# A change to a kernel

A Trainium2 kernel in Tile. Each change is traced through the code before it is run; then its result is given, and at the end why.

## The reference

~~~python
import numpy as np
def setup_inputs():
    B, S, N, D = (16, 4096, 2048, 512)
    return {'x': np.random.randn(B, S, D).astype(np.float32), 'indices': np.sort(np.stack([np.random.choice(S, N, replace=False) for _ in range(B)]), axis=1).astype(np.int64), 'w': np.random.randn(D, D).astype(np.float32)}
def reference(x, indices, w):
    B, S, D = x.shape
    N = indices.shape[1]
    b_idx = np.arange(B)[:, None]
    gathered = x[b_idx, indices, :].copy()
    cs = np.cumsum(gathered, axis=1)
    return np.matmul(cs, w).astype(np.float32)
import numpy as _np_drawn
_drawn = setup_inputs
def setup_inputs():
    _np_drawn.random.seed(137565180)
    return _drawn()
~~~

## The kernel

This version passes the check below.

~~~python
from contextlib import ExitStack
import concourse.bass as bass
import concourse.tile as tile
from concourse import bass_utils, mybir
from concourse.masks import make_identity
from concourse._compat import with_exitstack
P = 128
FP32 = mybir.dt.float32
FP16 = mybir.dt.float16
U32 = mybir.dt.uint32
@with_exitstack
def kernel_body(
    ctx: ExitStack,
    tc: tile.TileContext,
    x: bass.AP,
    indices: bass.AP,
    w: bass.AP,
    out: bass.AP,
):
    nc = tc.nc
    B, S, D = x.shape
    N = indices.shape[1]
    R = 2
    Q = P // R
    DC = D // P
    NT = N // P
    T = B * NT
    FIRST = 2
    AHEAD = 44
    assert D == 512 and N % (R * P) == 0 and T % P == 0
    x_flat = x.rearrange("b s d -> (b s) d")
    const = ctx.enter_context(tc.tile_pool(name="const", bufs=1))
    gp = ctx.enter_context(tc.tile_pool(name="gp", bufs=AHEAD + 4))
    csp = ctx.enter_context(tc.tile_pool(name="csp", bufs=5))
    outp = ctx.enter_context(tc.tile_pool(name="outp", bufs=10))
    psA = ctx.enter_context(tc.tile_pool(name="psA", bufs=3, space=bass.MemoryType.PSUM))
    psB = ctx.enter_context(tc.tile_pool(name="psB", bufs=5, space=bass.MemoryType.PSUM))
    ctx.enter_context(tc.manual_schedule())
    idx_first = const.tile([P, FIRST, 2], U32)
    with nc.allow_non_contiguous_dma(reason="a few indices, one per partition"):
        nc.sync.dma_start(
            out=idx_first[:],
            in_=indices[0, 0 : FIRST * P].bitcast(U32).rearrange("(t p w) -> p t w", p=P, w=2),
        )
    KI = T // P
    idx_rows = indices.bitcast(U32).rearrange("b (t q) -> (b t) q", q=2 * P)
    idx64 = const.tile([P, KI, 2 * P], U32)
    for k in range(KI):
        nc.sync.dma_start(out=idx64[:, k, :], in_=idx_rows[k * P : (k + 1) * P, :])
    w32 = const.tile([P, DC, D], FP32)
    nc.sync.dma_start(out=w32[:], in_=w.rearrange("(c p) d -> p c d", p=P))
    ut = const.tile([P, R, Q], FP16)
    nc.gpsimd.memset(ut[:], 1.0)
    nc.gpsimd.affine_select(
        out=ut[:],
        in_=ut[:],
        compare_op=mybir.AluOpType.is_ge,
        fill=0.0,
        base=0,
        pattern=[[1, R], [R, Q]],
        channel_multiplier=-1,
    )
    ident = const.tile([P, P], FP32)
    make_identity(nc, ident[:])
    idxf = const.tile([P, KI, P], FP32)
    idxg = const.tile([P, KI, P], U32)
    w16 = const.tile([P, DC, D], FP16)
    g16s, cst, obs = {}, {}, {}
    def gather(t):
        g16s[t] = gp.tile([P, D], FP16, name="g16")
        ap = idx_first[:, t, 0:1] if t < FIRST else idxg[:, t // P, t % P : t % P + 1]
        nc.gpsimd.indirect_dma_start(
            out=g16s[t][:],
            out_offset=None,
            in_=x_flat,
            in_offset=bass.IndirectOffsetOnAxis(ap=ap, axis=0),
            element_offset=(t // NT) * S * D,
        )
    def cumsum_tile(t):
        g, r = divmod(t, R)
        if r == 0:
            cst[g] = csp.tile([P, DC, R, P], FP16, name="csT")
        csT = cst[g]
        g16 = g16s.pop(t)
        pa = psA.tile([P, DC, R, Q], FP32, name="pa")
        for c in range(DC):
            nc.tensor.matmul(
                out=pa[:, c],
                lhsT=g16[:, c * P : (c + 1) * P],
                rhs=ut[:],
                start=(c == 0),
                stop=(c == DC - 1),
            )
        dst = csT[:, :, :, r * Q : (r + 1) * Q]
        if t % NT == 0:
            nc.vector.tensor_copy(out=dst, in_=pa[:])
            return
        if r == 0:
            last = cst[g - 1][:, :, R - 1, P - 1 : P]
        else:
            last = csT[:, :, R - 1, r * Q - 1 : r * Q]
        nc.vector.tensor_tensor(
            out=dst,
            in0=pa[:],
            in1=last.unsqueeze(2).broadcast_to([P, DC, R, Q]),
            op=mybir.AluOpType.add,
        )
    def project_tile(t):
        g, r = divmod(t, R)
        if r == 0:
            obs[g] = outp.tile([P, R, D], FP32, name="ob")
        csT = cst[g]
        pb = psB.tile([P, D], FP32, name="pb")
        for c in range(DC):
            nc.tensor.matmul(
                out=pb[:],
                lhsT=csT[:, c, r, :],
                rhs=w16[:, c, :],
                start=(c == 0),
                stop=(c == DC - 1),
            )
        nc.scalar.copy(out=obs[g][:, r, :], in_=pb[:])
        if r == R - 1:
            b, h = divmod(g, NT // R)
            dst = out[b, h * R * P : (h + 1) * R * P, :].rearrange("(p j) d -> p j d", j=R)
            nc.sync.dma_start(out=dst, in_=obs.pop(g)[:])
    for t in range(FIRST):
        gather(t)
    for k in range(KI):
        nc.vector.tensor_copy(out=idxf[:, k, :], in_=idx64[:, k, 0::2])
        idx_ps = psB.tile([P, P], FP32, name="idx_ps", tag="pb")
        nc.tensor.transpose(out=idx_ps[:], in_=idxf[:, k, :], identity=ident[:])
        nc.vector.tensor_copy(out=idxg[:, k, :], in_=idx_ps[:])
    for t in range(FIRST, AHEAD):
        gather(t)
    nc.scalar.copy(out=w16[:], in_=w32[:])
    LAG = R
    for t in range(T + LAG):
        if t + AHEAD < T:
            gather(t + AHEAD)
        if t < T:
            cumsum_tile(t)
        if t >= LAG:
            project_tile(t - LAG)
_INS = ['x', 'indices', 'w']
_OUTS = [((16, 2048, 512), 'float32')]
def kernel(**inputs):
    import numpy as _np
    import concourse.bacc as _bacc
    import concourse.tile as _tile
    from concourse import mybir as _mybir
    from concourse.bass_utils import run_bass_kernel_spmd as _run
    nc = _bacc.Bacc("TRN2", target_bir_lowering=False, num_devices=1)
    arrays, args = {}, []
    for name in _INS:
        a = _np.ascontiguousarray(inputs[name])
        if a.dtype.kind in "iu":
            a = a.astype(_np.int64)
        arrays[f"in_{name}_dram"] = a
        args.append(nc.dram_tensor(f"in_{name}_dram", a.shape, _mybir.dt.from_np(a.dtype), kind="ExternalInput").ap())
    for i, (shape, dtype) in enumerate(_OUTS):
        dt = _mybir.dt.from_np(_np.dtype(dtype))
        args.append(nc.dram_tensor(f"out_{i}_dram", shape, dt, kind="ExternalOutput").ap())
    with _tile.TileContext(nc) as tc:
        kernel_body(tc, *args)
    r = _run(nc, [arrays], core_ids=[0])
    got = tuple(r.results[0][f"out_{i}_dram"] for i in range(len(_OUTS)))
    return got[0]
~~~

## The check

Each version is built for the chip and then run in the instruction-level simulator with its race detector on. The run must end, and the outputs must be finite and agree with the reference within bounds. A version can fail by a data race, a semaphore race, a deadlock, NaN or inf, wrong values, a read of memory that it has not written, or a refusal by the build. The simulator fills memory that was never written with NaN and refuses most reads of bytes that still belong to an earlier tile. Tile gives a tile its slot at its first write; tiles of one tag take their slots in the order in which the code first writes them, while other ready work may be reordered; a deadlock over slots is found when the kernel is built.

## Change 1, to the kernel above

~~~diff
--- before.py
+++ after.py
@@ -2,12 +2,19 @@
 import concourse.bass as bass
 import concourse.tile as tile
 from concourse import bass_utils, mybir
-from concourse.masks import make_identity
 from concourse._compat import with_exitstack
 P = 128
 FP32 = mybir.dt.float32
 FP16 = mybir.dt.float16
 U32 = mybir.dt.uint32
+class Lane:
+    def __init__(self, eng):
+        self.eng = eng
+        self.seen = {}
+    def need(self, sem, value):
+        if value > 0 and self.seen.get(sem.num, 0) < value:
+            self.eng.wait_ge(sem, value)
+            self.seen[sem.num] = value
 @with_exitstack
 def kernel_body(
     ctx: ExitStack,
@@ -25,31 +32,151 @@
     DC = D // P
     NT = N // P
     T = B * NT
-    FIRST = 2
-    AHEAD = 44
+    G = T // R
+    GB = NT // R
+    KI = T // P
+    FIRST = R
+    NG = 16
+    NH = 3
+    NA = 4
+    NB = 2
+    NC = 4
+    NO = 8
+    AH = 2
     assert D == 512 and N % (R * P) == 0 and T % P == 0
     x_flat = x.rearrange("b s d -> (b s) d")
     const = ctx.enter_context(tc.tile_pool(name="const", bufs=1))
-    gp = ctx.enter_context(tc.tile_pool(name="gp", bufs=AHEAD + 4))
-    csp = ctx.enter_context(tc.tile_pool(name="csp", bufs=5))
-    outp = ctx.enter_context(tc.tile_pool(name="outp", bufs=10))
-    psA = ctx.enter_context(tc.tile_pool(name="psA", bufs=3, space=bass.MemoryType.PSUM))
-    psB = ctx.enter_context(tc.tile_pool(name="psB", bufs=5, space=bass.MemoryType.PSUM))
-    ctx.enter_context(tc.manual_schedule())
+    ps = ctx.enter_context(tc.tile_pool(name="ps", bufs=1, space=bass.MemoryType.PSUM))
     idx_first = const.tile([P, FIRST, 2], U32)
+    idx64 = const.tile([P, KI, 2 * P], U32)
+    idxf = const.tile([P, KI, P], FP32)
+    idxg = const.tile([P, KI, P], U32)
+    w32 = const.tile([P, DC, D], FP32)
+    w16 = const.tile([P, DC, D], FP16)
+    ut = const.tile([P, R, Q], FP16)
+    ident = const.tile([P, P], FP32)
+    g32 = [const.tile([P, R, D], FP32, name=f"g32_{i}") for i in range(NG // R)]
+    g16 = [const.tile([P, R, D], FP16, name=f"g16_{i}") for i in range(NH)]
+    cst = [const.tile([P, DC, R, P], FP16, name=f"cst{i}") for i in range(NC)]
+    ob = [const.tile([P, R, D], FP32, name=f"ob{i}") for i in range(NO)]
+    pa = [ps.tile([P, DC, R, Q], FP32, name=f"pa{i}") for i in range(NA)]
+    pb = [ps.tile([P, R, D], FP32, name=f"pb{i}") for i in range(NB)]
+    ctx.enter_context(tc.tile_critical(no_gpsimd_drain=False))
+    def sem(name):
+        return tc.alloc_semaphore(name)
+    s_first, s_w, s_ut, s_wc, s_if, s_pt, s_prep = (
+        sem(f"s_{n}") for n in ("first", "w", "ut", "wc", "if", "pt", "prep")
+    )
+    s_idx = [sem(f"s_idx{k}") for k in range(KI)]
+    s_g = [sem(f"s_g{i}") for i in range(NG)]
+    s_o = [sem(f"s_o{i}") for i in range(NO)]
+    s_c = sem("s_c")
+    s_a = sem("s_a")
+    s_d = sem("s_d")
+    s_b = sem("s_b")
+    s_e = sem("s_e")
+    pool, pe, dve, act, sp = (
+        Lane(e) for e in (nc.gpsimd, nc.tensor, nc.vector, nc.scalar, nc.sync)
+    )
+    def gather(t):
+        g, r = divmod(t, R)
+        pool.need(s_c, g + 1 - NG // R)
+        if t < FIRST:
+            pool.need(s_first, 16)
+            ap = idx_first[:, t, 0:1]
+        else:
+            pool.need(s_prep, t // P + 1)
+            ap = idxg[:, t // P, t % P : t % P + 1]
+        nc.gpsimd.indirect_dma_start(
+            out=g32[g % (NG // R)][:, r, :],
+            out_offset=None,
+            in_=x_flat,
+            in_offset=bass.IndirectOffsetOnAxis(ap=ap, axis=0),
+            element_offset=(t // NT) * S * D,
+        ).then_inc(s_g[t % NG], 16)
+    def cast(g):
+        for t in range(R * g, R * g + R):
+            act.need(s_g[t % NG], 16 * (t // NG + 1))
+        act.need(s_a, R * (g - NH + 1))
+        nc.scalar.copy(out=g16[g % NH][:], in_=g32[g % (NG // R)][:]).then_inc(s_c, 1)
+    def sums(t):
+        g, r = divmod(t, R)
+        pe.need(s_c, g + 1)
+        pe.need(s_ut, 2)
+        pe.need(s_d, t - NA + 1)
+        for c in range(DC):
+            mm = nc.tensor.matmul(
+                out=pa[t % NA][:, c],
+                lhsT=g16[g % NH][:, r, c * P : (c + 1) * P],
+                rhs=ut[:],
+                start=(c == 0),
+                stop=(c == DC - 1),
+            )
+        mm.then_inc(s_a, 1)
+    def carry(t):
+        g, r = divmod(t, R)
+        dve.need(s_b, R * (g - NC + 1))
+        dve.need(s_a, t + 1)
+        dst = cst[g % NC][:, :, :, r * Q : (r + 1) * Q]
+        if t % NT == 0:
+            nc.vector.tensor_copy(out=dst, in_=pa[t % NA][:]).then_inc(s_d, 1)
+            return
+        e = (r - 1) % R
+        last = cst[(t - 1) // R % NC][:, :, R - 1, e * Q + Q - 1 : e * Q + Q]
+        dve.need(s_d, t)
+        nc.vector.tensor_tensor(
+            out=dst,
+            in0=pa[t % NA][:],
+            in1=last.unsqueeze(2).broadcast_to([P, DC, R, Q]),
+            op=mybir.AluOpType.add,
+        ).then_inc(s_d, 1)
+    def project(g, j):
+        pe.need(s_wc, 1)
+        pe.need(s_d, R * (g + 1))
+        pe.need(s_e, g - NB + 1)
+        for c in range(DC):
+            mm = nc.tensor.matmul(
+                out=pb[g % NB][:, j],
+                lhsT=cst[g % NC][:, c, j, :],
+                rhs=w16[:, c, :],
+                start=(c == 0),
+                stop=(c == DC - 1),
+            )
+        mm.then_inc(s_b, 1)
+    def drain(g):
+        act.need(s_o[g % NO], 16 * (g // NO))
+        act.need(s_b, R * (g + 1))
+        nc.scalar.copy(out=ob[g % NO][:], in_=pb[g % NB][:]).then_inc(s_e, 1)
+    def store(g):
+        b, h = divmod(g, GB)
+        dst = out[b, h * R * P : (h + 1) * R * P, :].rearrange("(p j) d -> p j d", j=R)
+        sp.need(s_e, g + 1)
+        nc.sync.dma_start(out=dst, in_=ob[g % NO][:]).then_inc(s_o[g % NO], 16)
     with nc.allow_non_contiguous_dma(reason="a few indices, one per partition"):
         nc.sync.dma_start(
             out=idx_first[:],
             in_=indices[0, 0 : FIRST * P].bitcast(U32).rearrange("(t p w) -> p t w", p=P, w=2),
-        )
-    KI = T // P
+        ).then_inc(s_first, 16)
     idx_rows = indices.bitcast(U32).rearrange("b (t q) -> (b t) q", q=2 * P)
-    idx64 = const.tile([P, KI, 2 * P], U32)
-    for k in range(KI):
-        nc.sync.dma_start(out=idx64[:, k, :], in_=idx_rows[k * P : (k + 1) * P, :])
-    w32 = const.tile([P, DC, D], FP32)
-    nc.sync.dma_start(out=w32[:], in_=w.rearrange("(c p) d -> p c d", p=P))
-    ut = const.tile([P, R, Q], FP16)
+    for k in range(KI):
+        nc.sync.dma_start(
+            out=idx64[:, k, :], in_=idx_rows[k * P : (k + 1) * P, :]
+        ).then_inc(s_idx[k], 16)
+    nc.sync.dma_start(out=w32[:], in_=w.rearrange("(c p) d -> p c d", p=P)).then_inc(s_w, 16)
+    for g in range(G):
+        store(g)
+    for g in range(G - NO, G):
+        sp.need(s_o[g % NO], 16 * (g // NO + 1))
+    nc.gpsimd.memset(ident[:], 1.0)
+    nc.gpsimd.affine_select(
+        out=ident[:],
+        in_=ident[:],
+        compare_op=mybir.AluOpType.is_equal,
+        fill=0.0,
+        base=0,
+        pattern=[[-1, P]],
+        channel_multiplier=1,
+    ).then_inc(s_ut, 1)
     nc.gpsimd.memset(ut[:], 1.0)
     nc.gpsimd.affine_select(
         out=ut[:],
@@ -59,89 +186,41 @@
         base=0,
         pattern=[[1, R], [R, Q]],
         channel_multiplier=-1,
-    )
-    ident = const.tile([P, P], FP32)
-    make_identity(nc, ident[:])
-    idxf = const.tile([P, KI, P], FP32)
-    idxg = const.tile([P, KI, P], U32)
-    w16 = const.tile([P, DC, D], FP16)
-    g16s, cst, obs = {}, {}, {}
-    def gather(t):
-        g16s[t] = gp.tile([P, D], FP16, name="g16")
-        ap = idx_first[:, t, 0:1] if t < FIRST else idxg[:, t // P, t % P : t % P + 1]
-        nc.gpsimd.indirect_dma_start(
-            out=g16s[t][:],
-            out_offset=None,
-            in_=x_flat,
-            in_offset=bass.IndirectOffsetOnAxis(ap=ap, axis=0),
-            element_offset=(t // NT) * S * D,
-        )
-    def cumsum_tile(t):
-        g, r = divmod(t, R)
-        if r == 0:
-            cst[g] = csp.tile([P, DC, R, P], FP16, name="csT")
-        csT = cst[g]
-        g16 = g16s.pop(t)
-        pa = psA.tile([P, DC, R, Q], FP32, name="pa")
-        for c in range(DC):
-            nc.tensor.matmul(
-                out=pa[:, c],
-                lhsT=g16[:, c * P : (c + 1) * P],
-                rhs=ut[:],
-                start=(c == 0),
-                stop=(c == DC - 1),
-            )
-        dst = csT[:, :, :, r * Q : (r + 1) * Q]
-        if t % NT == 0:
-            nc.vector.tensor_copy(out=dst, in_=pa[:])
-            return
-        if r == 0:
-            last = cst[g - 1][:, :, R - 1, P - 1 : P]
-        else:
-            last = csT[:, :, R - 1, r * Q - 1 : r * Q]
-        nc.vector.tensor_tensor(
-            out=dst,
-            in0=pa[:],
-            in1=last.unsqueeze(2).broadcast_to([P, DC, R, Q]),
-            op=mybir.AluOpType.add,
-        )
-    def project_tile(t):
-        g, r = divmod(t, R)
-        if r == 0:
-            obs[g] = outp.tile([P, R, D], FP32, name="ob")
-        csT = cst[g]
-        pb = psB.tile([P, D], FP32, name="pb")
-        for c in range(DC):
-            nc.tensor.matmul(
-                out=pb[:],
-                lhsT=csT[:, c, r, :],
-                rhs=w16[:, c, :],
-                start=(c == 0),
-                stop=(c == DC - 1),
-            )
-        nc.scalar.copy(out=obs[g][:, r, :], in_=pb[:])
-        if r == R - 1:
-            b, h = divmod(g, NT // R)
-            dst = out[b, h * R * P : (h + 1) * R * P, :].rearrange("(p j) d -> p j d", j=R)
-            nc.sync.dma_start(out=dst, in_=obs.pop(g)[:])
-    for t in range(FIRST):
+    ).then_inc(s_ut, 1)
+    for t in range(T):
         gather(t)
     for k in range(KI):
-        nc.vector.tensor_copy(out=idxf[:, k, :], in_=idx64[:, k, 0::2])
-        idx_ps = psB.tile([P, P], FP32, name="idx_ps", tag="pb")
-        nc.tensor.transpose(out=idx_ps[:], in_=idxf[:, k, :], identity=ident[:])
-        nc.vector.tensor_copy(out=idxg[:, k, :], in_=idx_ps[:])
-    for t in range(FIRST, AHEAD):
-        gather(t)
-    nc.scalar.copy(out=w16[:], in_=w32[:])
-    LAG = R
-    for t in range(T + LAG):
-        if t + AHEAD < T:
-            gather(t + AHEAD)
-        if t < T:
-            cumsum_tile(t)
-        if t >= LAG:
-            project_tile(t - LAG)
+        dve.need(s_idx[k], 16)
+        nc.vector.tensor_copy(out=idxf[:, k, :], in_=idx64[:, k, 0::2]).then_inc(s_if, 1)
+    for k in range(KI):
+        pe.need(s_ut, 1)
+        pe.need(s_if, k + 1)
+        nc.tensor.transpose(
+            out=pb[k % NB][:, 0, :P], in_=idxf[:, k, :], identity=ident[:]
+        ).then_inc(s_pt, 1)
+    for k in range(KI):
+        dve.need(s_pt, k + 1)
+        nc.vector.tensor_copy(out=idxg[:, k, :], in_=pb[k % NB][:, 0, :P]).then_inc(s_prep, 1)
+    for t in range(T):
+        carry(t)
+    for t in range(R * AH):
+        sums(t)
+    pe.need(s_prep, KI)
+    for g in range(G):
+        for j in range(R):
+            t = R * (g + AH) + j
+            if t < T:
+                sums(t)
+            project(g, j)
+    cast(0)
+    act.need(s_w, 16)
+    nc.scalar.copy(out=w16[:], in_=w32[:]).then_inc(s_wc, 1)
+    for g in range(1, AH + 1):
+        cast(g)
+    for g in range(G):
+        if g + AH + 1 < G:
+            cast(g + AH + 1)
+        drain(g)
 _INS = ['x', 'indices', 'w']
 _OUTS = [((16, 2048, 512), 'float32')]
 def kernel(**inputs):
~~~

### Trace

1. The hunks, in order.
- Hunk 1 drops `make_identity` and adds `Lane.need`, which emits `wait_ge` only for a positive value above the last one that engine waited for.
- Hunk 2 replaces the rotating pools with fixed rings: `g32` (8), `g16` (3), `cst` (4), `ob` (8), PSUM `pa` (4), `pb` (2, now [P,2,512]). Everything runs in `tile_critical` with 38 hand-managed semaphores. Gathers land in fp32 and ScalarE casts them. It also holds the SP stream and a hand-built `ident`.
- Hunk 3 removes the old helpers and emits the Pool, DVE, PE and ACT streams. Tile's automatic waits go with the removed code.

2. Constants and space. NT=16, T=256, G=128, GB=8, KI=2. Each `pa` is 4·2·64·4 = 2048 B, one bank; each `pb` is 4096 B, two banks. The total 4+4 = 8 banks is 16384 B, exactly the limit. SBUF per partition: `g32` 32 KiB, `g16` 6, `cst` 8, `ob` 32, constants about 17; roughly 95 KiB against about 208.

3. Pool neighbours: can `affine_select(out=ident[:], in_=ident[:])` read before `memset(ident[:], 1.0)` has landed? No semaphore stands between them, nor between the pair on `ut`. The Trainium skill, GPSIMD Engine Reference, warns that consecutive Pool instructions are no barrier between cores. It also states that core k serves partitions 16k..16k+15 of every instruction and starts the next one once it has finished its share of the previous one. Both instructions cover partitions 0–127 with no partition shift, so each core reads only what it wrote itself. The hazard described needs a different core as writer, and here the per-core order applies. This pair rests on that order alone.

4. `ident` and `s_ut`. `pattern=[[-1, P]]` with `channel_multiplier=1` gives p−j; `is_equal` keeps 1.0 on the diagonal and fills 0 elsewhere. Could `pe.need(s_ut, 1)` be met by the `ut` increment? Both increments come from the Pool queue, which is strict FIFO per core. An instruction completes only when all eight cores are done, so `ident` completes first. `sums` waits for 2, which covers both.

5. Index path. `idx64[:, k]` is loaded with its own `s_idx[k]`; DVE waits 16, copies to `idxf`, increments `s_if`. Transpose k waits `s_if ≥ k+1` and writes `pb[0]` or `pb[1]`, which are different banks. DVE reads after `s_pt ≥ k+1`. `project(0,0)` overwrites that bank of `pb[0]`; `pe.need(s_prep, KI)` precedes the loop and orders it after both reads. Gathers 0–1 wait `s_first`, 2–127 wait `s_prep ≥ 1`, 128–255 wait `s_prep ≥ 2`.

6. Gathers and `s_g`: can two DMAs in flight fill one count? Gather 16 (g=8) shares `s_g[0]` and `g32[0]` with gather 0 and waits `s_c ≥ 1`. That is cast(0), which had waited `s_g[0] ≥ 16` and `s_g[1] ≥ 16`. Gather 101 (g=50) waits `s_c ≥ 43`, cast(42), the reader of tiles 84–85 in slot 2. Gather 255 waits 120, cast(119), slot 7. cast(127) waits `s_g[14]` and `s_g[15]` ≥ 256, sixteen DMAs each. One DMA per semaphore is in flight at a time.

7. `g16`. cast(3) rewrites slot 0 after `s_a ≥ 2`, sums 0–1. cast(127) rewrites slot 1 after `s_a ≥ 250`, sums through 249, group 124. `sums(t)` reads after `s_c ≥ g+1`. The `w16` copy increments `s_wc`, so `s_c` counts casts only.

8. `pa`. sums(4) reuses `pa[0]` after `s_d ≥ 1`, carry(0); sums(255) waits 252, carry(251), slot 3. The four matmuls write disjoint 128-column ranges of one bank with `start` on the first only. The Trainium skill, PSUM — Partial Sum Buffer, gives this as a working idiom, since later writes find their bits clear and overwrite. The increment sits on the last matmul, and matmuls complete in program order. `carry` waits `s_a ≥ t+1`.

9. `cst` and `last`. For r=1, e=0 gives column 63 of the same group; for r=0, e=1 gives column 127 of group g−1. Both match the old indices. The DVE read-after-write is covered by `dve.need(s_d, t)`. The `t % NT == 0` branch skips that wait: does carry(16) overwrite `cst[0]` columns 0:64 too early? Their readers are project(4,·) and carry(9) at column 63. `s_b ≥ 10` covers project(4,1), which had waited `s_d ≥ 10`, so carry(9) is finished. Column 127 of that slot is read by carry(10) and rewritten by carry(17), behind `s_d ≥ 17`.

10. `pb`, `ob`, output. project(g,j) writes one bank, 512 fp32, after `s_d ≥ 2g+2` and `s_e ≥ g−1`, which is drain(g−2) on the same slot. drain(g) reads both banks after `s_b ≥ 2g+2`. drain(8) waits `s_o[0] ≥ 16`, store(0); drain(127) waits `s_o[7] ≥ 240`. store(8) increments `s_o[0]` only after `s_e ≥ 9`, hence after that wait. The tail waits 256 on all eight. Row mapping `(p j)` pairs with `cst[:, c, j, :]` as in the reference order: row 2p+j.

11. Is there a cycle? Start: gathers 0–1, cast(0), transposes, `s_prep`, gathers 2–15, casts 1–2, sums 0–3. In PE trip g, sums(2g+4) needs cast(g+2), issued in ACT trip g−1 behind drain(g−2), which needs PE trip g−2. That cast needs `s_a ≥ 2g`, and PE has produced 2g+4. sums(2g+5) and project(g,0) need `s_d ≥ 2g+2`; carry(2g+1) needs `s_a ≥ 2g+2` and `s_b ≥ 2g−6`, both earlier. At g=0, cast(3) needs `s_a ≥ 2` from the prologue. At g=124 cast(127) is issued, and PE uses it at g=125. SP blocks at store(0) only after issuing all loads. Every wait points backwards.

12. Operands and values. The gather is now fp32 to fp32 from GpSimd. The ScalarE cast is SBUF to SBUF and rounds to the fp16 that the DMA produced before. PSUM is written only by TensorE in fp32, and `tensor_tensor` has one PSUM input. The arithmetic chain is unchanged.

13. Weighing. No cross-engine access lacks a wait, and no count is ambiguous or unreachable. The riskiest new access is the read `in_=ident[:]` (and `in_=ut[:]`) straight after its `memset`. It has no semaphore and is closed only by the identical full-partition operands and the per-core order of step 3. If the race detector demands an explicit wait there, a data race would be the first failure. The next riskiest, project(0,0) over the transpose bank, is closed by `pe.need(s_prep, KI)`. The forecast is a pass, with a data race as the main alternative.

Verdict before the run: it passes the check (chance of passing: 56 in 100).

### Result

The version failed with a data race.

~~~text
RaceCondition: Single-core race (core 0)
READ(ident_68) without proper synchronization with prior op WRITE(ident_68) which is Pool instruction #5, but this READ is only synchronized with Pool instructions through #4.
Prior Instruction I-368 :  PL Memset out=[dt.float32@ident_68_set:[[128, 128], [1, 128]]] mode=Const constant=1065353216 
Current Instruction I-369 :  PL TensorScalarAffineSelect out=[dt.float32@ident_68_set:[[128, 128], [1, 128]]] in=[R[Pool_zero], dt.float32@ident_68_set:[[128, 128], [1, 128]]] base=0 pattern=[[-1, 128]] channel_multiplier=1 compare_op=AluOpType.is_equal fill_value=nan  update:S[s_ut]++1
~~~

## Trying a fix

The message names `ident_68`: I-368, the Pool `Memset`, is Pool instruction #5, while I-369, the `TensorScalarAffineSelect` that reads it and updates `s_ut`, is synchronized only through #4. The change replaced `make_identity` and Tile's automatic waits with `nc.gpsimd.memset(ident[:], 1.0)` directly followed by `affine_select` inside `tile_critical`. Step 3 accepted per-core order as enough, but the check requires a completion wait even for identical partitions. Only the selects increment `s_ut`, so nothing signals either memset before its own select. The `ut` pair repeats the slip. The repair signals each memset's completion and makes Pool wait before its select. A separate semaphore leaves the meanings of `s_ut` counts 1 and 2 intact for PE.

~~~diff
--- before.py
+++ after.py
@@ -71,4 +71,5 @@
     s_g = [sem(f"s_g{i}") for i in range(NG)]
     s_o = [sem(f"s_o{i}") for i in range(NO)]
+    s_ms = sem("s_ms")
     s_c = sem("s_c")
     s_a = sem("s_a")
@@ -168,5 +169,6 @@
     for g in range(G - NO, G):
         sp.need(s_o[g % NO], 16 * (g // NO + 1))
-    nc.gpsimd.memset(ident[:], 1.0)
+    nc.gpsimd.memset(ident[:], 1.0).then_inc(s_ms, 1)
+    pool.need(s_ms, 1)
     nc.gpsimd.affine_select(
         out=ident[:],
@@ -178,5 +180,6 @@
         channel_multiplier=1,
     ).then_inc(s_ut, 1)
-    nc.gpsimd.memset(ut[:], 1.0)
+    nc.gpsimd.memset(ut[:], 1.0).then_inc(s_ms, 1)
+    pool.need(s_ms, 2)
     nc.gpsimd.affine_select(
         out=ut[:],
~~~

Each select now waits for its own memset: count 1 covers `ident`, count 2 covers `ut`. The second increment is issued after the first wait, so neither count is ambiguous, and no wait depends on another engine. The hand-managed semaphores rise from 38 to 39; memory totals stay unchanged. The ring waits recount correctly, including `cst` reuse and the PSUM handoffs. The remaining risk is a second ordering fault that this early stop hid, so a pass is likely. Chance of passing: 86 in 100.

The patched version passed the check.

The run confirms that, with completion waits before both selects, the check finds no further race, deadlock or wrong value; the patched version was not run on a chip. It does not test the `ut` hunk alone, so a race there without it remains unproven. The patch cures the unsynchronized reads and keeps the whole change. It also places `memset(ut[:], 1.0)` behind `pool.need(s_ms, 1)`, which that memset does not itself need.

## Why change 1 failed

The rule that decides is the check's: a read must be synchronized with the prior write, on the same engine too. The earlier kernel had such a pair on `ut`, but outside `tile_critical`, where Tile generates the semaphores.

The check is stricter here than the measurement in the Trainium skill, GPSIMD Engine Reference, which reports stale reads where a different core wrote the partitions. Both instructions cover the same 128 partitions, so harm on a chip is unsettled.

The trace in hindsight. Step 3 found the pair, noted "No semaphore stands between them", and closed it with "here the per-core order applies". That took a core's start order as proof that its writes had landed. The cited page ties landed writes to completion and says that completion does not hold back the next Pool instruction. A measurement of the cross-core case does not make the same-core case safe.

The printed code showed the gap: step 1 noted that Tile's waits were gone, and the kernel guards its DVE read-after-write with `dve.need(s_d, t)`. Step 13 named this read as riskiest and a data race as the alternative, yet repeated that per-core order closed it and ranked a pass above the race.

The counts in steps 2 and 5 to 11 recount correctly, and the patched version passed with them untouched. The other risk named, project(0,0) over the transpose bank, is closed by `pe.need(s_prep, KI)` and is no fault.

To carry over. When code moves into `tile_critical`, check each instruction that reads what an earlier one wrote, on the same engine too, such as Pool's `memset` then `affine_select`, for a wait before the reader that covers the writer's completion. The race detector did not accept queue order with identical partitions here.
